# A change to a kernel

A Trainium2 kernel in raw Bass. Each change is traced through the code before it is run; then its result is given, and at the end why.

## The inputs

From the reference program:

~~~python
D_MODEL = 1024
BATCH = 1
SEQ = 1024
DEPTH = 1
DEC_BATCH = 8
DEC_SEQ = 8
PAST_LEN = 2048
PAGE_SIZE = 128
D_MIX = D_MODEL
N_HEADS_ATT = 8
HEAD_DIM_ATT = (D_MIX // 2) // N_HEADS_ATT
ATT_W = N_HEADS_ATT * HEAD_DIM_ATT
N_IDX_HEADS = 4
IDX_DIM = 64
TOP_K_MAX = 256
Q_BLOCK = 128
N_HEADS_GDN = 4
HEAD_DIM_K = 128
HEAD_DIM_V = (D_MIX - ATT_W) // N_HEADS_GDN
GDN_K = N_HEADS_GDN * HEAD_DIM_K
GDN_V = N_HEADS_GDN * HEAD_DIM_V
CONV_W = 4
CONV_CH = 2 * GDN_K + GDN_V
CHUNK = 64
D_FF = 4 * D_MODEL
EPS = 1e-6
SPLIT_SIZES = (ATT_W, ATT_W, ATT_W, N_IDX_HEADS * IDX_DIM, IDX_DIM, N_IDX_HEADS,
               CONV_CH, N_HEADS_GDN, N_HEADS_GDN, GDN_V)
N_IN = 3 * ATT_W + N_IDX_HEADS * IDX_DIM + IDX_DIM + N_IDX_HEADS + CONV_CH + 2 * N_HEADS_GDN + GDN_V
kernel_name = 'hybrid_dsa_gated_deltanet_step'
_drawn_inputs = setup_inputs
def setup_inputs(seed: int = 0) -> dict:
    key = jax.random.key(seed)
    ks = jax.random.split(key, 24)
    f32 = jnp.float32
    nrm = lambda k, shape, s: jax.random.normal(k, shape, f32) * s
    n_pages = PAST_LEN // PAGE_SIZE
    n_used = DEC_BATCH * n_pages
    n_phys = n_used + n_used // 4
    perm = jax.random.permutation(ks[0], n_phys).astype(jnp.int32)
    page_table = perm[:n_used].reshape(DEC_BATCH, n_pages)
    dt = jnp.exp(jax.random.uniform(ks[1], (DEPTH, N_HEADS_GDN), f32, math.log(1e-3), math.log(1e-1)))
    dt_bias = dt + jnp.log(-jnp.expm1(-dt))
    a_log = jnp.log(jax.random.uniform(ks[2], (DEPTH, N_HEADS_GDN), f32, 1.0, 16.0))
    return {
        'x_prompt': nrm(ks[3], (BATCH, SEQ, D_MODEL), 1.0),
        'x_sample': nrm(ks[4], (DEC_BATCH, DEC_SEQ, D_MODEL), 1.0),
        'cache_k': nrm(ks[5], (DEPTH, n_phys, PAGE_SIZE, N_HEADS_ATT, HEAD_DIM_ATT), 1.0),
        'cache_v': nrm(ks[6], (DEPTH, n_phys, PAGE_SIZE, N_HEADS_ATT, HEAD_DIM_ATT), 1.0),
        'cache_kidx': nrm(ks[7], (DEPTH, n_phys, PAGE_SIZE, IDX_DIM), 1.0),
        'state_ssm': nrm(ks[8], (DEPTH, DEC_BATCH, N_HEADS_GDN, HEAD_DIM_K, HEAD_DIM_V), HEAD_DIM_K ** -0.5),
        'state_conv': nrm(ks[9], (DEPTH, DEC_BATCH, CONV_W - 1, CONV_CH), 1.0),
        'page_table': page_table,
        'norm_mix': 1.0 + nrm(ks[10], (DEPTH, D_MODEL), 0.02),
        'w_in': nrm(ks[11], (DEPTH, D_MODEL, N_IN), D_MODEL ** -0.5),
        'conv_w': nrm(ks[12], (DEPTH, CONV_W, CONV_CH), CONV_W ** -0.5),
        'a_log': a_log,
        'dt_bias': dt_bias,
        'norm_gdn_out': 1.0 + nrm(ks[13], (DEPTH, HEAD_DIM_V), 0.02),
        'w_out': nrm(ks[14], (DEPTH, D_MIX, D_MODEL), D_MIX ** -0.5),
        'norm_mlp': 1.0 + nrm(ks[15], (DEPTH, D_MODEL), 0.02),
        'w_up': nrm(ks[16], (DEPTH, D_MODEL, D_FF), D_MODEL ** -0.5),
        'w_down': nrm(ks[17], (DEPTH, D_FF, D_MODEL), D_FF ** -0.5),
        'norm_final': 1.0 + nrm(ks[18], (D_MODEL,), 0.02),
    }
def setup_inputs(seed=0):
    import zlib
    import numpy as np
    out = dict(_drawn_inputs(seed))
    spreads = {}
    factors = {'norm_gdn_out': 6.383, 'norm_mlp': 3.308, 'norm_final': 2.903}
    for name, (base, spread) in spreads.items():
        noise = np.random.default_rng([zlib.crc32(name.encode()), seed]).standard_normal(out[name].shape)
        drawn = base * np.exp(spread * noise) if base else spread * noise
        out[name] = __import__('jax').numpy.asarray(drawn.astype(out[name].dtype))
    for name, factor in factors.items():
        out[name] = (out[name] * factor).astype(out[name].dtype)
    return out
~~~

## The kernel

This version passes the check below. Parts that the changes do not touch are left out, as marked.

~~~python
from contextlib import ExitStack
import numpy as np
import concourse.bass as bass
from concourse import mybir
F32 = mybir.dt.float32
F32R = mybir.dt.float32r
BF16 = mybir.dt.bfloat16
I32 = mybir.dt.int32
ALU = mybir.AluOpType
ACT = mybir.ActivationFunctionType
AX_X = mybir.AxisListType.X
P = 128
D = 1024
KD = D // P
SEQ = 1024
NT = SEQ // P
DB, DS = 8, 8
NS = DB * DS
# ... lines 19 to 26 left out
G, DK = 4, 128
# ... lines 28 to 46 left out
HALF = P // 2
# ... lines 48 to 50 left out
def constants():
    r = np.arange(P)
    row, col = r[:, None], r[None, :]
# ... lines 54 to 61 left out
    half, hcol = row % HALF, np.arange(HALF)[None, :]
# ... lines 63 to 98 left out
    at, where = 0, {}
# ... lines 100 to 111 left out
        self.at = start
    def take(self, n):
        self.at += n
        return self.at - n
LASTING = 12053 - 256
STORES = ("kidx", "mix0", "mix1", "mix2", "mix3", "conv", "ssm", "y")
class Kernel:
    def __init__(self, nc, ctx, a):
        self.nc, self.ctx, self.a = nc, ctx, a
        self.in_use = []
        self.stored = {n: nc.alloc_semaphore(name=n + "_stored") for n in STORES}
# ... lines 123 to 134 left out
        self.banks = ctx.enter_context(nc.psum_tensor("banks", [P, 8 * 512], F32))
        self.psum = [self.banks[:, i * 512:(i + 1) * 512] for i in range(8)]
# ... lines 137 to 156 left out
        self.psC = self.view(m.take(CC), CC)
# ... lines 158 to 172 left out
    def view(self, at, *dims):
        n = int(np.prod(dims))
        lo, hi, of = ((0, LASTING, self.arena) if at < LASTING else (LASTING, self.split, self.work) if at < self.split
                      else (self.split, self.words, self.upper))
        assert at + n <= hi, (at, n)
        ap = of[:, at - lo:at - lo + n]
        if len(dims) == 2:
            ap = ap.rearrange("p (a b) -> p a b", a=dims[0])
        if len(dims) == 3:
            ap = ap.rearrange("p (a b c) -> p a b c", a=dims[0], b=dims[1])
        return ap
# ... lines 184 to 196 left out
    def sem(self, name):
        self.in_use.append(self.nc.alloc_semaphore(name=name))
        return self.in_use[-1]
# ... lines 200 to 228 left out
        rows, sc = self.scores[i]
# ... lines 230 to 233 left out
        rows, sc = self.scores[i]
# ... lines 235 to 243 left out
        rows = self.scores[tiles[0]][0]
# ... lines 245 to 250 left out
        part = slice(tiles[0], tiles[-1] + 1)
        rows = self.scores[tiles[0]][0]
# ... lines 253 to 267 left out
        rows, sc = self.scores[i]
# ... lines 269 to 279 left out
        rows, _ = self.scores[i]
# ... lines 281 to 301 left out
        part, rows = slice(tiles[0], tiles[-1] + 1), self.scores[tiles[0]][0]
# ... lines 303 to 306 left out
        rows, sc = self.scores[i]
# ... lines 308 to 315 left out
        for at in range(0, w, step):
# ... lines 317 to 335 left out
    tiles = [("ki", 0, OFF_KI, DI + NI + 2 * G)] + [("qi", f, OFF_QI + f * P, P) for f in range(2)]
# ... lines 337 to 345 left out
def stage_mixer_projection(k):
    nc, a = k.nc, k.a
    tiles = front_tiles()
    NF = len(tiles)
    NB = 3
# ... lines 351 to 459 left out
    def load_pages(q, x):
        half, g, bb = x // 8, x // 4 % 2, x % 4
# ... lines 462 to 467 left out
    with nc.Block() as block:
        @block.sync
        def _(sp):
            w = a["w_in"][0].rearrange("(k p) n -> p k n", p=P)
            ident_at, ident_w = CONST_AT["ident"]
            sp.dma_start(k.c["ident"], a["const"][:, ident_at:ident_at + ident_w]).then_inc(ident_landed, 16)
# ... lines 474 to 512 left out
        def _(pool):
# ... lines 514 to 522 left out
            def low(n):
                pool.wait_ge(w_hi, n + 1)
                cols = tiles[n][3]
                pool.tensor_tensor(k.fw_lo[:, n % 2, :, 0:cols], raw[:, :, 0:cols], k.fw_hi[:, n % 2, :, 0:cols], ALU.subtract).then_inc(w_lo, 1)
# ... lines 527 to 530 left out
            for t in range(NX):
                r = rows_of(t)
                for half in range(2):
                    part, cols = slice(4 * half, 4 * half + 4), slice(t * P, t * P + r)
                    pool.wait_ge(rounded, 2 * t + half + 1)
                    pool.tensor_tensor(k.f_lo[:, part, cols], tmp[t % 2][half][:, :, 0:r], k.f_hi[:, part, cols], ALU.subtract).then_inc(rest, 1)
# ... lines 537 to 563 left out
        def _(pe):
# ... lines 565 to 578 left out
            def turn(n, j):
# ... lines 580 to 585 left out
                bank = k.psum[NB]
# ... lines 587 to 694 left out
        def _(act):
# ... lines 696 to 704 left out
            def keep(n, j):
# ... lines 706 to 708 left out
                bank = k.psum[s % NB]
                act.wait_ge(made, s + 1)
                if kind == "c":
                    if j == 0:
# ... lines 713 to 719 left out
                        act.activation(xc[:, f, 0:CW - 1], k.eps.to_broadcast([P, CW - 1]), ACT.Copy, scale=0.0).then_inc(kept, 1)
                    if j < 2:
                        act.copy(xc[:, f, CW - 1 + at:CW - 1 + at + w], bank[:, 0:w]).then_inc(kept, 1)
                    else:
                        act.copy(xc[:, f, CW - 1 + at:CW - 1 + SEQ], bank[:, 0:SEQ - at]).then_inc(kept, 1)
                        act.copy(smp[n % 2], bank[:, SEQ - at:w]).then_inc(kept, 1)
                elif kind == "qi":
                    act.copy(qiT[:, f, at:at + w], bank[:, 0:w]).then_inc(kept, 1)
# ... lines 728 to 737 left out
            def keep_turned(n, j):
# ... lines 739 to 742 left out
                bank = k.psum[NB]
                if kind == "ki" and j < 2:
                    act.copy(k.kiwi[:, 4 * j:4 * j + 4, :], bank[:, 0:4 * cols].rearrange("p (t c) -> p t c", t=4)).then_inc(turn_kept, 1)
                elif kind == "ki":
                    act.copy(k.psI[0:NS, IX_KI:IX_KI + DI], bank[0:NS, 0:DI]).then_inc(turn_kept, 1)
                    act.copy(k.psI[0:NS, IX_WI:IX_W], bank[0:NS, DI:cols]).then_inc(turn_kept, 1)
                elif j < 2:
                    if j == 0 and n - 2 >= 0 and tiles[n - 2][0] in TURNED:
                        act.wait_ge(out_t[n % 2], 16 * t_sent(n - 2))
                    act.copy(stage_t[n % 2][:, 4 * j:4 * j + 4, :].rearrange("p t c -> p (t c)"), bank[:, :]).then_inc(turn_kept, 1)
                else:
                    dst = {"qi": k.psI, "q": k.psA, "k": k.psA[:, AW:], "v": k.psA[:, 2 * AW:], "z": k.psZ, "c": k.psC}[kind]
                    act.copy(dst[0:NS, f * P:(f + 1) * P], bank[0:NS, 0:P]).then_inc(turn_kept, 1)
            def relu(i):
                t, c, w, f = items[i]
                for par in range(2):
                    bank = k.psum[4 + 2 * (i % 2) + par]
                    act.wait_ge(p_made, 2 * i + par + 1)
                    act.activation(bank[:, 0:w], bank[:, 0:w], ACT.Relu).then_inc(p_relued, 1)
# ... lines 762 to 795 left out
            def high_x(t):
                r = rows_of(t)
                for half in range(2):
                    act.wait_ge(x_kept, 2 * t + half + 1)
                    act.copy(k.f_hi[:, 4 * half:4 * half + 4, t * P:t * P + r], tmp[t % 2][half][:, :, 0:r]).then_inc(rounded, 1)
# ... lines 801 to 840 left out
        def _(dve):
            def sum_heads(i):
# ... lines 843 to 852 left out
                if f == 1 and c + w == (t + 1) * P:
                    own = k.scP[t][:, t * P:(t + 1) * P]
                    dve.wait_ge(p_summed, 2 * i + 2)
                    dve.tensor_tensor(own, own, k.c["score_causal"], ALU.add).then_inc(masked, 1)
# ... lines 857 to 862 left out
            def sample_lay():
# ... lines 864 to 867 left out
                for g in range(2):
                    at = (NI + 1) * NS + g * NI
                    dve.tensor_tensor(w_pick[g], k.psum[7][:, at:at + NI], k.c["head_ix"], ALU.mult).then_inc(s_prep, 1)
# ... lines 871 to 881 left out
            def sample_drain(half):
                dve.wait_ge(s_summed, 4 * (half + 1))
# ... lines 884 to 902 left out
            def keep_x(t):
# ... lines 904 to 909 left out
                for half in range(2):
                    src = k.psum[4 + 2 * (t % 2) + half][:, :].rearrange("p (f n) -> p f n", f=4)[:, :, 0:r]
                    g = k.g_mix[:, 4 * half:4 * half + 4].unsqueeze(2).to_broadcast([P, 4, r])
                    dve.tensor_tensor(tmp[t % 2][half][:, :, 0:r], src, g, ALU.mult).then_inc(x_kept, 1)
# ... lines 914 to 920 left out
            dve.tensor_copy(k.b["ident"], k.c["ident"])
# ... lines 922 to 996 left out
def stage_conv(k):
# ... lines 998 to 1002 left out
    k.gates = k.view(m.take(4 * n_all * G), 4, n_all * G)
# ... lines 1004 to 1014 left out
    landed, out_sem = k.sem("cv_landed"), k.stored["conv"]
    turned, tails, laid = k.sem("cv_turned"), k.sem("cv_tails"), k.sem("cv_laid")
# ... lines 1017 to 1020 left out
    class Steps:
# ... lines 1022 to 1032 left out
        def sync(sp):
# ... lines 1034 to 1036 left out
            for b in range(DB):
                sp.dma_start(a["new_conv_sample"][0, b], k.psC[b * DS + DS - CW + 1:(b + 1) * DS, :]).then_inc(out_sem, 16)
            sp.dma_start(a["new_k_sample"][0].rearrange("b t h d -> (b t) (h d)"), k.psA[0:NS, AW:2 * AW]).then_inc(out_sem, 16)
            sp.dma_start(a["new_v_sample"][0].rearrange("b t h d -> (b t) (h d)"), k.psA[0:NS, 2 * AW:3 * AW]).then_inc(out_sem, 16)
            sp.wait_ge(tails, 3)
            sp.dma_start(a["new_conv_prompt"][0, 0], tail[0:CW - 1, :]).then_inc(out_sem, 16)
            sp.wait_ge(z_landed, 16)
            sp.wait_ge(out_sem, 16 * (DB + 3))
# ... lines 1045 to 1083 left out
        def vector(dve):
# ... lines 1085 to 1090 left out
            dve.tensor_tensor(w[0], ab[:, :, 0:G], k.a_row[:, G:2 * G].unsqueeze(1).to_broadcast([P, n_all, G]), ALU.add).then_inc(gate_v, 1)
            dve.wait_ge(turned, 1)
            dve.tensor_copy(xs[:, :, 0:CW - 1], k.psum[3][:, 0:CF * DB * (CW - 1)].rearrange("p (f j) -> p f j", j=CW - 1)).then_inc(laid, 1)
            for i in range(2):
                dve.tensor_copy(xs[:, i * 6 * DB:(i + 1) * 6 * DB, CW - 1:], k.psum[4 + i][:, 0:6 * NS].rearrange("p (f j) -> p f j", j=DS)).then_inc(laid, 1)
            dve.wait_ge(laid, 3)
# ... lines 1097 to 1125 left out
class Lengths:
# ... lines 1127 to 1131 left out
        self.rows = self.KEY_ROW + 2 * G
# ... lines 1133 to 1136 left out
        self.wide = k.view(m.take(512), 512)
        self.size, self.log_size, self.inverse, self.root = (k.view(m.take(self.n), NT + 1, G) for _ in range(4))
        assert m.at <= k.words
        self.sample_bank, self.bank, self.turned_bank = k.psum[5], k.psum[6], k.psum[7]
# ... lines 1141 to 1143 left out
        rows = self.turned_bank[:, 0:4 * self.rows].rearrange("p (i r) -> p i r", i=4)[:, :, part * self.KEY_ROW:part * self.KEY_ROW + 2 * G]
# ... lines 1145 to 1151 left out
        for part in range(2):
# ... lines 1153 to 1160 left out
        row = self.prompt[n][1]
# ... lines 1162 to 1166 left out
    def copy(self, dve):
        dve.wait_ge(self.summed, len(self.prompt))
        dve.tensor_copy(self.wide[0:self.rows, :], self.bank[0:self.rows, :]).then_inc(self.copied, 1)
# ... lines 1170 to 1180 left out
def stage_l2norm(k, gates):
    nc = k.nc
    L = k.lengths
    with nc.Block() as block:
# ... lines 1185 to 1207 left out
        def _(dve):
# ... lines 1209 to 1211 left out
            gates.vector_last(dve)
def stage_gates(k):
    m = Map(k.free_at)
    RING = 4
    k.KD, k.AQ = [], []
# ... lines 1217 to 1219 left out
    k.temp_at = (m.take(SLOT_WORDS), k.hT_at)
    k.S0_at = m.take(DB * G * DK)
    k.sq_at = m.take(512)
    k.S_at = m.take(2 * 512)
    k.junk_at = m.take(G * DK // 2)
# ... lines 1225 to 1227 left out
    k.uS = k.view(m.take(512), G, P)
    k.decay_sum, k.gcb, k.ngc, k.egc, k.ebc, k.ekd, k.egl, k.gl, k.t1, k.bnk, k.eps_q = (k.view(m.take(n), NT + 1, G) for _ in range(11))
    L = k.lengths
    k.gb = k.view(m.take(DB * G), DB, G)
# ... lines 1232 to 1241 stand in the diff
        @staticmethod
        def tensor(pe):
            gf = flat(g)
            pe.matmul(k.psum[0][:, 0:np_], k.c["tri"], gf[:, 0:np_], start=True, stop=True)
            pe.matmul(k.psum[0][:, np_:n], k.c["tri_s"], gf[:, np_:n], start=True, stop=True)
            pe.matmul(k.psum[1][:, 0:np_], k.c["ones"], gf[:, 0:np_], start=True, stop=True)
# ... lines 1248 to 1253 stand in the diff
                              g[0:NS, NT:NT + 1, :].to_broadcast([NS, DB, G]), ALU.mult).then_inc(base, 1)
# ... lines 1255 to 1260 stand in the diff
            dve.tensor_tensor(flat(k.t1), flat(k.gl), flat(k.decay_sum), ALU.subtract).then_inc(diff, 1)
            dve.wait_ge(L.turned, 1)
            dve.tensor_scalar(L.size[:, 0:NT, :].rearrange("p (j i) h -> p j i h", j=2), L.of(1), EPS, None, ALU.add).then_inc(sized, 1)
            dve.tensor_scalar(k.eps_q[:, 0:NT, :].rearrange("p (j i) h -> p j i h", j=2), L.of(0), EPS, EPS * DK, ALU.add, ALU.mult)
            dve.wait_ge(L.summed_s, 2)
            dve.tensor_scalar(L.size[:, NT, :], L.of_sample(1), EPS, None, ALU.add).then_inc(sized, 1)
            dve.tensor_scalar(k.eps_q[:, NT, :], L.of_sample(0), EPS, EPS * DK, ALU.add, ALU.mult)
            dve.wait_ge(sized, 2)
            dve.reciprocal(L.inverse, L.size).then_inc(inverted, 1)
            dve.wait_ge(inverted, 1)
# ... lines 1271 to 1276 stand in the diff
            dve.tensor_tensor(flat(k.bnk), flat(beta), flat(L.root), ALU.mult)
            dve.wait_ge(done, 1)
            dve.wait_ge(inverted, 2)
            dve.tensor_tensor(flat(k.ebc), flat(k.egc), flat(L.inverse), ALU.mult)
        @staticmethod
        def scalar(act):
# ... lines 1283 to 1285 left out
            act.activation(flat(k.egc), flat(k.decay_sum), ACT.Exp).then_inc(done, 1)
# ... lines 1287 to 1290 left out
            act.activation(k.eglS, k.psum[2][:, 0:DB * G], ACT.Exp)
    return Steps
PAIRS = [(0, 1), (2, 3), (4, 5), (6, 7), (8,)]
SLOT_WORDS = 5 * 512 + 2 * G * HALF + G * HALF
def stage_chunks(k):
    nc, a = k.nc, k.a
    S = 2
    t_at = [Map(at) for at in k.temp_at]
# ... lines 1299 to 1305 stand in the diff
     solved, left) = (k.sems("ch_" + n, S) for n in names)
    decayed, low_made, cleared = k.sems("ch_decayed", S), k.sems("ch_low_made", S), k.sem("ch_cleared")
    IN_HALF = LEVELS - 1
    levels = lambda t: IN_HALF if t < NT else S_LEVELS
    halves = lambda t: [(slice(i * HALF, (i + 1) * HALF), slice(i * HALF, (i + 1) * HALF)) for i in range(2 if t < NT else 1)]
    a_half, b_half = slice(0, HALF), slice(HALF, P)
    mix = k.view(k.hT_at, KD, TOK)
    z = k.view(k.z_at, NT, G, DK)
    zS = k.psZ[0:NS, :].rearrange("p (h d) -> p h d", h=G)
    S0 = k.view(k.S0_at, DB * G, DK)
    m = Map(k.S_at)
    St = [k.view(m.take(512), G, DK) for _ in range(2)]
    junk = k.view(k.junk_at, G * DK // 2).bitcast(BF16)
    vnew = [k.view(t_at[1].take(512), G, DK) for _ in range(2)]
# ... lines 1320 to 1327 stand in the diff
    names = ("ws", "qs", "vnew", "av", "kv", "state", "fade", "out", "sq", "sum", "root", "inv", "gated", "turned", "kept")
    (ws, qs, vn, av, kv, state, fade, outs, sqd, sm, root, inv, gated, o_turned, o_kept) = (k.sem("sc_" + n) for n in names)
    landed, out_sem = k.sem("sc_landed"), k.stored["ssm"]
    k.early_landed = k.sem("sc_early_landed")
    m = Map(k.free_at + (NT + 1) * 512)
    k.early_q, k.early_k = (k.view(m.take(4 * 2 * P), 4, 2 * P) for _ in range(2))
# ... lines 1334 to 1339 stand in the diff
    def bank(s, i, r):
        return k.psum[4 * s + i].rearrange("p (h n) -> p h n", h=G)[0:r, :, 0:r]
    def half_bank(s, i):
        return k.psum[4 * s + i].rearrange("p (h n) -> p h n", n=HALF)
    with nc.Block() as block:
        @block.sync
        def _(sp):
            sp.dma_start(S0, a["state_ssm"][0].rearrange("b h k v -> k (b h) v")).then_inc(landed, 16)
            sp.wait_ge(solved[0], LAST + 1)
            sp.wait_ge(av, NT)
            cols = slice(0, 2 * P)
            sp.dma_start(k.early_q, a["q_T"].rearrange("(f p) n -> p f n", p=P)[:, :, cols]).then_inc(k.early_landed, 16)
            sp.dma_start(k.early_k, a["k_T"].rearrange("(f p) n -> p f n", p=P)[:, :, cols]).then_inc(k.early_landed, 16)
            rows = a["new_v_prompt"][0, 0].rearrange("t h d -> t (h d)").rearrange("(t p) n -> p t n", p=P)
# ... lines 1354 to 1362 stand in the diff
                pe.wait_ge(state, t + 1)
                pe.wait_ge(left[t % 2], 2 * (t // 2 + 1))
                for h in range(G):
                    last = pe.matmul(heads(k.psum[WS])[:, h, :], gdn_view(k, t, 1)[:, h, :], St[t % 2][:, h, :], start=True, stop=True)
                last.then_inc(ws, 1)
            def step(t):
                pe.wait_ge(vn, t + 1)
                if t >= 2:
                    pe.wait_ge(o_kept, t - 1)
                for h in range(G):
                    last = pe.matmul(heads(k.psum[KV])[:, h, :], k.KD[t][:, h, :], vnew[t % 2][:, h, :], start=True, stop=True)
# ... lines 1374 to 1376 left out
                for h in range(G):
                    last = pe.matmul(heads(k.psum[AV])[:, h, :], k.AQ[t][:, h, :], vnew[t % 2][:, h, :], start=True, stop=True)
                last.then_inc(av, 1)
                for h in range(G):
                    last = pe.matmul(heads(k.psum[QS])[:, h, :], gdn_view(k, t, 0)[:, h, :], St[t % 2][:, h, :], start=True, stop=True)
                last.then_inc(qs, 1)
            def turn(t):
                r = rows_of(t)
                src = o[t % 2] if t < NT else oS
# ... lines 1386 to 1389 left out
                for h in range(G):
                    last = pe.transpose(k.psum[KV][:, h * P:h * P + r], src[0:r, h, :], k.c["ident"][0:r, 0:r])
                last.then_inc(o_turned, 1)
            def unit(u):
                part, h = units[u]
# ... lines 1395 to 1405 stand in the diff
                    return
# ... lines 1407 to 1413 left out
            for i, pair in enumerate(PAIRS):
                for s, t in enumerate(pair):
# ... lines 1416 to 1420 left out
                    for part, b in ((1, 0), (2, 1)):
                        for h in range(G):
# ... lines 1423 to 1431 stand in the diff
                    r = rows_of(t)
                    pe.wait_ge(kept[s], i + 1)
                    kT, qT = gdn_view(k, t, 1), gdn_view(k, t, 0)
                    for h in range(G):
                        pe.matmul(bank(s, 0, r)[:, h, :], kT[:, h, :], kT[:, h, :], start=True, stop=True)
                    for h in range(G):
                        last = pe.matmul(bank(s, 1, r)[:, h, :], kT[:, h, :], qT[:, h, :], start=True, stop=True)
                    last.then_inc(gram[s], 1)
                for l in range(IN_HALF):
                    for s, t in enumerate(pair):
# ... lines 1442 to 1447 left out
                        for h in range(G):
                            for rows, cols in halves(t):
                                right = ZM[s][rows, h, :] if l else k.c["ident"][rows, cols]
# ... lines 1451 to 1464 left out
                        last.then_inc(y_made[s], 1)
# ... lines 1466 to 1472 stand in the diff
                        pe.wait_ge(lower[s], i + 1)
# ... lines 1474 to 1483 left out
                for s, t in enumerate(pair):
# ... lines 1485 to 1494 left out
                        pe.matmul(k.psum[4 * s + 2][0:r, h * P:(h + 1) * P], full[s][0:r, h, 0:r], vb[s][0:r, h, :], start=True, stop=True)
# ... lines 1496 to 1505 stand in the diff
            pe.wait_ge(vn, NT + 1)
            pe.wait_ge(outs, NT)
            for h in range(G):
                last = pe.matmul(k.psum[AV][0:NS, h * DK:(h + 1) * DK], k.AQ[NT][0:NS, h, 0:NS], k.uS[0:NS, h, :], start=True, stop=True)
            last.then_inc(av, 1)
            pe.wait_ge(vm_sem, 1)
            for n in range(2 * G):
# ... lines 1513 to 1520 stand in the diff
            def fade_state(t):
# ... lines 1522 to 1527 left out
            def keep_output(t):
                r = rows_of(t)
                act.wait_ge(o_turned, t + 1)
                act.copy(mix[:, KD // 2:KD, t * P:t * P + r], heads(k.psum[KV])[:, :, 0:r]).then_inc(o_kept, 1)
            def squares(t):
# ... lines 1533 to 1535 left out
                for h in range(G):
                    last = act.activation(junk[:, h * DK:(h + 1) * DK], o[t % 2][:, h, :], ACT.Square, accum_out=stat[:, 0, t * G + h:t * G + h + 1])
# ... lines 1538 to 1583 left out
            n = slice(NT * G, (NT + 1) * G)
            act.wait_ge(o_steps, 4)
# ... lines 1586 to 1588 left out
        def _(pool):
            for i, pair in enumerate(PAIRS):
                for s, t in enumerate(pair):
                    r = rows_of(t)
                    ident, low = (k.b[n][0:r, :] for n in ("ident_half", "first_low"))
                    wide = lambda x, n: x.unsqueeze(1).to_broadcast([n, G, HALF])
# ... lines 1595 to 1599 left out
                    for half, (rows, cols) in enumerate(halves(t)):
                        pool.tensor_tensor(TG[s][rows, :, 0:HALF], Lm[s][rows, :, cols], wide(low[rows], HALF), ALU.mult).then_inc(low_made[s], 1)
                        pool.wait_ge(low_made[s], 3 * i + half + 1)
# ... lines 1603 to 1608 stand in the diff
            def new_values(t):
                dve.wait_ge(ws, t + 1)
                if t >= 2:
                    dve.wait_ge(av, t - 1)
                dve.tensor_tensor(vnew[t % 2], gdn_view(k, t, 2), heads(k.psum[WS]), ALU.subtract).then_inc(vn, 1)
            def new_state(t):
# ... lines 1615 to 1617 left out
                dve.tensor_tensor(new, new, heads(k.psum[KV]), ALU.add).then_inc(state, 1)
            def output(t):
# ... lines 1620 to 1623 left out
                dve.tensor_tensor(o[t % 2], heads(k.psum[QS]), k.egc[:, t, :].unsqueeze(2).to_broadcast([P, G, DK]), ALU.mult).then_inc(o_steps_p, 1)
                dve.wait_ge(o_steps_p, t + 1)
                dve.tensor_tensor(o[t % 2], o[t % 2], heads(k.psum[AV]), ALU.add).then_inc(outs, 1)
            def sizes(i):
                cols = slice(2 * (i - 1) * G, 2 * i * G)
                dve.wait_ge(sqd, 2 * i)
                eps_q = k.eps_q[:, 2 * (i - 1):2 * i, :].rearrange("p t h -> p (t h)")
                dve.scalar_tensor_tensor(out=stat[:, 0, cols], in0=stat[:, 0, cols], scalar=1.0 / DK, in1=eps_q,
                                         op0=ALU.mult, op1=ALU.add).then_inc(sm, 1)
            def inverses(i):
                cols = slice(2 * (i - 1) * G, 2 * i * G)
# ... lines 1635 to 1641 left out
                last.then_inc(gated, 1)
            def mask(u):
# ... lines 1644 to 1654 stand in the diff
            for s in range(S):
                dve.memset(full[s][HALF:P, :, 0:HALF], 0.0).then_inc(cleared, 1)
            for i, pair in enumerate(PAIRS):
# ... lines 1658 to 1668 stand in the diff
                    kk, vv = (k.psum[4 * s + b][0:r, :].rearrange("p (h n) -> p h n", h=G) for b in (0, 1))
                    dve.wait_ge(turned[s], i + 1)
                    if i:
                        dve.wait_ge(solved[s], i)
                    dve.tensor_tensor(kbe[s][0:r], kk, wide(k.ebc), ALU.mult)
                    dve.tensor_tensor(k.KD[t][0:r], kk, wide(k.ekd), ALU.mult)
                    dve.tensor_tensor(vb[s][0:r], vv, wide(k.bnk), ALU.mult).then_inc(kept[s], 1)
# ... lines 1676 to 1678 left out
                for s, t in enumerate(pair):
# ... lines 1680 to 1683 left out
                    dve.tensor_tensor(L, bank(s, 0, r), L, ALU.mult)
                    dve.tensor_tensor(A, bank(s, 1, r), A, ALU.mult).then_inc(built[s], 1)
                for l in range(IN_HALF):
                    for s, t in enumerate(pair):
# ... lines 1688 to 1695 left out
                        else:
                            ident = k.b["ident_half"][0:r, :].unsqueeze(1).to_broadcast([r, G, HALF])
                            last.then_inc(first[s], 1)
                            dve.wait_ge(first[s], i + 1)
                            dve.tensor_tensor(ZM[s][0:r, 0:G, :], X[s][0:r], ident, ALU.add).then_inc(grown[s], 1)
                    for s, t in enumerate(pair):
# ... lines 1702 to 1710 left out
                        else:
                            low, up = a_half, b_half
                            dve.tensor_tensor(full[s][up, :, up], ZM[s][up, 0:G, :], y[up, 0:G, :], ALU.add).then_inc(lower[s], 1)
                            dve.tensor_tensor(ZM[s][low, G:2 * G, :], ZM[s][low, G:2 * G, :], y[low, G:2 * G, :], ALU.add)
# ... lines 1715 to 1721 stand in the diff
                        if i >= 2:
                            gate(first_step - 1)
# ... lines 1724 to 1729 left out
                        new_state(first_step + 1)
                    if 0 < i < LAST and l == 4:
# ... lines 1732 to 1738 stand in the diff
                mask(u)
            sizes(LAST)
            inverses(LAST)
            gate(NT - 2)
# ... lines 1743 to 1756 stand in the diff
            dve.wait_ge(o_steps, 1)
            dve.tensor_tensor(oS[0:NS], oS[0:NS], heads(k.psum[AV])[0:NS], ALU.add).then_inc(o_steps, 1)
            dve.wait_ge(o_steps, 2)
            dve.tensor_tensor(sqS[0:NS], oS[0:NS], oS[0:NS], ALU.mult).then_inc(o_steps, 1)
            dve.wait_ge(o_steps, 3)
            dve.reduce_sum(stat[0:NS, 0, n], sqS[0:NS], AX_X).then_inc(inv, 1)
            dve.tensor_tensor(oS[0:NS], oS[0:NS], zS, ALU.mult)
# ... lines 1764 to 1776 stand in the diff
            dve.wait_ge(root, LAST + 1)
            dve.reciprocal(stat[0:NS, 2, n], stat[0:NS, 1, n]).then_inc(inv, 1)
            dve.wait_ge(inv, LAST + 2)
            dve.tensor_tensor(oS[0:NS], oS[0:NS], wide(stat[0:NS, 2, n]), ALU.mult).then_inc(gated, 1)
# ... lines 1781 to 1785 left out
class PageStream:
    def __init__(self, k):
        self.k = k
        self.units = [(it, c, b2) for it in range(DB // 2) for c in range(NPG // 4) for b2 in range(2)]
# ... lines 1790 to 1809 left out
def stage_prompt_attention(k):
# ... lines 1811 to 1822 left out
    wide = [k.psC[:, i * P:(i + 1) * P] for i in range(2)]
# ... lines 1824 to 1833 left out
    laid, scores, maxed, lowered, exped, inverted, widened, turned, kept_v, kept_a, made, out = (k.sem("pa_" + n) for n in names)
# ... lines 1835 to 1847 left out
    with nc.Block() as block:
# ... lines 1849 to 1862 left out
        def _(pool):
            pool.memset(second[:, 0:P], 0.0).then_inc(laid, 1)
            pool.tensor_copy(second[:, P:2 * P], k.b["attn_causal"]).then_inc(laid, 1)
# ... lines 1866 to 1870 left out
        def _(pe):
# ... lines 1872 to 1889 left out
            def turn(n):
# ... lines 1891 to 1904 left out
                pe.transpose(k.psum[bank_of(at)][:, 0:P], wide[n % 2], k.c["ident"]).then_inc(turned, 1)
# ... lines 1906 to 1958 left out
        def _(dve):
            def maxes(n):
                t = items[n][0]
                w = (t + 1) * P
                mask = k.b["attn_causal"] if t == 0 else second if t == 1 else k.maskP[t]
                if n == 0:
                    dve.wait_ge(laid, 2)
# ... lines 1966 to 1973 left out
            def widen(n):
# ... lines 1975 to 1979 left out
                dve.tensor_copy(wide[n % 2].rearrange("p (h d) -> p h d", h=2), inv[:, n, :].unsqueeze(2).to_broadcast([P, 2, HD])).then_inc(widened, 1)
# ... lines 1981 to 2004 left out
def stage_sample_attention(k):
# ... lines 2006 to 2012 left out
    S = [k.view(m.take(LS), LS) for _ in range(2)]
# ... lines 2014 to 2023 left out
    (zero, prep_pe, prep, k_turned, kept_a, kept_v, qk, scores, copied, maxed, exped, inverted, p_turned,
     p_kept, v_used, out, out_kept, o_turned, laid) = (k.sem("sa_" + n) for n in names)
    loads = k.stream.units
    PG = NCH + 1
    with nc.Block() as block:
# ... lines 2029 to 2045 left out
        def _(pe):
# ... lines 2047 to 2063 left out
            def products(m):
                it, c = m // NCH, m % NCH
                i = it * (NCH + 1) + c
                bank = k.psum[4 + i % 2]
# ... lines 2068 to 2077 left out
            def new_keys(it):
                i = it * (NCH + 1) + NCH
                bank = k.psum[4 + i % 2]
# ... lines 2081 to 2088 left out
            def turn_weights(it, g):
                n = it * PG + g
                if g == 0:
                    pe.wait_ge(exped, it + 1)
                    if it:
                        pe.wait_ge(laid, 8 * it)
# ... lines 2095 to 2186 left out
        def _(dve):
# ... lines 2188 to 2202 left out
            def lay_output(it):
                dve.wait_ge(o_turned, it + 1)
                for h in range(H):
# ... lines 2206 to 2208 left out
                    dve.tensor_copy(dst, src).then_inc(laid, 1)
# ... lines 2210 to 2243 left out
def stage_output_projection(k):
# ... lines 2245 to 2272 left out
    with (nc.sbuf_tensor("op_raw", [P, RING, D], F32) as raw, nc.sbuf_tensor("op_w_hi", [P, RING, D], F32R) as whi,
# ... lines 2274 to 2317 left out
        def _(act):
# ... lines 2319 to 2336 left out
            for g in range(NG + 1):
                for f in range(KD):
# ... lines 2339 to 2345 left out
                    if g and f in keep_at:
                        t = GT * (g - 1) + keep_at[f]
                        r = rows_of(t)
                        for half in range(2):
                            act.wait_ge(kept, 2 * t + half + 1)
                            act.copy(k.h_hi[:, 4 * half:4 * half + 4, t * P:t * P + r], tmp[half][:, :, 0:r]).then_inc(rounded, 1)
        @block.vector
        def _(dve):
            def rest_of_rows(n):
                dve.wait_ge(w_hi, n + 1)
                dve.tensor_tensor(wlo[:, n % RING, :], raw[:, n % RING, :], whi[:, n % RING, :], ALU.subtract).then_inc(w_lo, 1)
            def rest_of_mix(f):
                dve.wait_ge(mix_hi, f + 1)
                dve.tensor_tensor(k.h_lo[:, f, :], mix[:, f, :], k.h_hi[:, f, :], ALU.subtract).then_inc(mix_lo, 1)
# ... lines 2360 to 2367 left out
            def keep(t):
# ... lines 2369 to 2372 left out
                for half in range(2):
# ... lines 2374 to 2376 left out
                    dve.tensor_tensor(tmp[half][:, :, 0:r], src, g, ALU.mult).then_inc(kept, 1)
                for half in range(2):
                    part, cols = slice(4 * half, 4 * half + 4), slice(t * P, t * P + r)
                    dve.wait_ge(rounded, 2 * t + half + 1)
                    dve.tensor_tensor(k.h_lo[:, part, cols], tmp[half][:, :, 0:r], k.h_hi[:, part, cols], ALU.subtract).then_inc(rest, 1)
# ... lines 2382 to 2403 left out
def stage_mlp(k):
# ... lines 2405 to 2421 left out
    with ExitStack() as ctx:
# ... lines 2423 to 2461 left out
        def _(pe):
            for kind, f in steps:
                if kind == "up":
                    pe.wait_ge(up_lo, f + 1)
                    for j, (at, w) in enumerate(pieces):
# ... lines 2467 to 2469 left out
                        bank = k.psum[n % 4]
# ... lines 2471 to 2477 left out
                for t in range(NT + 1):
                    r = rows_of(t)
                    for i in range(2):
# ... lines 2481 to 2483 left out
                        for e in (2 * f, 2 * f + 1):
                            cols, half = slice(t * P, t * P + r), slice(i * 512, (i + 1) * 512)
# ... lines 2486 to 2533 left out
        def _(dve):
            def rest_up(f):
                dve.wait_ge(up_hi, f + 1)
                dve.tensor_tensor(ulo[:, f % 2], raw_up[:, f % 2], uhi[:, f % 2], ALU.subtract).then_inc(up_lo, 1)
            def rest_down(n):
                dve.wait_ge(down_hi, n + 1)
                dve.tensor_tensor(dlo[:, n % 2, :], raw_down[:, n % 2, :], dhi[:, n % 2, :], ALU.subtract).then_inc(down_lo, 1)
# ... lines 2541 to 2549 left out
            def rest_hidden(f, j):
                at, w = pieces[j]
                dve.wait_ge(hid_hi, 3 * f + j + 1)
                dve.tensor_tensor(hlo[:, f % 3, at:at + w], tmp[:, j, 0:w], hhi[:, f % 3, at:at + w], ALU.subtract).then_inc(hid_lo, 1)
# ... lines 2554 to 2640 left out
~~~

## The check

Each version is built for the chip and then run in the instruction-level simulator with its race detector on. The run must end, and the outputs must be finite and agree with the reference within bounds. A version can fail by a data race, a semaphore race, a deadlock, NaN or inf, wrong values, a read of memory that it has not written, or a refusal by the build. The simulator fills memory that was never written with NaN and refuses most reads of bytes that still belong to an earlier tile.

## Change 1, to the kernel above

~~~diff
--- before.py
+++ after.py
@@ -1232,10 +1232,13 @@
     k.eglS = k.view(m.take(DB * G), DB * G)
     k.o_at = m.take(512)
     k.stat_at = m.take(3 * n)
+    COPY = HALF + n
+    k.decay_rows, decay_wide = k.view(m.take(P), P), k.view(m.take(COPY), COPY)
     assert m.at <= k.split, m.at
     g, beta, lnb = (k.gates[:, i, :].rearrange("p (t h) -> p t h", h=G) for i in range(3))
     summed, base, diff, done = k.sem("gt_summed"), k.sem("gt_base"), k.sem("gt_diff"), k.sem("gt_exp")
     logged, sized, inverted = k.sem("gt_logged"), k.sem("gt_sized"), k.sem("gt_inverted")
+    laid, rows_turned = k.sem("gt_rows_laid"), k.sem("gt_rows_turned")
     np_ = NT * G
     flat = lambda x: x.rearrange("p t h -> p (t h)")
     class Steps:
@@ -1248,6 +1251,8 @@
             pe.matmul(k.psum[1][:, np_:n], k.c["block_s"], gf[:, np_:n], start=True, stop=True)
             pe.wait_ge(base, 1)
             pe.matmul(k.psum[2][:, 0:DB * G], k.c["ones"][0:NS, :], k.gb[0:NS].rearrange("p b h -> p (b h)"), start=True, stop=True).then_inc(summed, 1)
+            pe.wait_ge(laid, 3)
+            pe.transpose(k.psum[0][0:COPY, P:2 * P], decay_wide, k.c["ident"]).then_inc(rows_turned, 1)
         @staticmethod
         def vector(dve):
             dve.tensor_tensor(k.gb[0:NS], k.c["in_batch"][0:NS].unsqueeze(2).to_broadcast([NS, DB, G]),
@@ -1255,6 +1260,10 @@
             dve.wait_ge(summed, 1)
             dve.tensor_copy(flat(k.decay_sum), k.psum[0][:, 0:n]).then_inc(base, 1)
             dve.tensor_copy(flat(k.gl), k.psum[1][:, 0:n]).then_inc(base, 1)
+            dve.memset(decay_wide, 0.0).then_inc(laid, 1)
+            dve.wait_ge(laid, 1)
+            for at in (0, HALF):
+                dve.tensor_copy(decay_wide[:, at:at + n], k.psum[0][:, 0:n]).then_inc(laid, 1)
             dve.wait_ge(base, 3)
             dve.tensor_tensor(flat(k.gcb), flat(k.decay_sum), flat(lnb), ALU.add).then_inc(diff, 1)
             dve.tensor_scalar(flat(k.ngc), flat(k.decay_sum), -1.0, None, ALU.mult).then_inc(diff, 1)
@@ -1271,6 +1280,8 @@
             dve.tensor_tensor(flat(L.inverse), flat(L.inverse), flat(beta), ALU.mult).then_inc(inverted, 1)
         @staticmethod
         def vector_last(dve):
+            dve.wait_ge(rows_turned, 1)
+            dve.tensor_copy(k.decay_rows[0:COPY, :], k.psum[0][0:COPY, P:2 * P])
             dve.wait_ge(logged, 2)
             dve.wait_ge(diff, 1)
             dve.tensor_tensor(flat(k.gcb), flat(k.gcb), flat(L.log_size), ALU.subtract)
@@ -1299,7 +1310,7 @@
     kbe, vb, Lm, TG, full = ([k.view(m.take(512), G, P) for m in t_at] for _ in range(5))
     ZM = [k.view(m.take(512), 2 * G, HALF) for m in t_at]
     X = [k.view(m.take(256), G, HALF) for m in t_at]
-    g = k.gates[:, 0, :].rearrange("p (t h) -> p t h", h=G)
+    ROWS = (NT + 1) * G
     names = ("spread", "turned", "decay", "kept", "gram", "built", "first", "x_made", "masked", "y_made", "grown", "lower", "crossed",
              "solved", "left")
     (spread, turned, decay, kept, gram, built, first, x_made, masked, y_made, grown, lower, crossed,
@@ -1320,8 +1331,8 @@
     assert t_at[1].at <= k.hT_at + KD // 2 * TOK
     o = [k.kiwi.rearrange("p t c -> p (t c)")[:, 0:512].rearrange("p (h d) -> p h d", h=G),
          k.psC[:, 0:512].rearrange("p (h d) -> p h d", h=G)]
-    state_mask = [k.psC[:, 512:1024], k.psC[:, 1024:1536], k.view(k.temp_at[1], 512)]
-    vnm = k.view(k.temp_at[1], G, DB * DK)
+    state_mask = [k.psC[:, 512:1024], k.psC[:, 1024:1536], k.view(k.temp_at[1] + G * 512, 512), k.view(k.temp_at[1] + (G + 1) * 512, 512)]
+    vnm = k.view(k.temp_at[1], G, DB // 2 * DK)
     oS, sqS = k.view(k.o_at, G, DK), k.view(k.sq_at, G, DK)
     stat = k.view(k.stat_at, 3, (NT + 1) * G)
     units = [(part, h) for part in (0, 1) for h in range(G)]
@@ -1334,6 +1345,7 @@
     k.early_v = k.view(m.take(2 * AW), 2, AW)
     mask_sem, with_state, vm_sem, kvS, addS, fadeS = (k.sem("sc_" + n) for n in ("mask", "with_state", "vmask", "kvS", "addS", "fadeS"))
     o_steps = k.sem("sc_sample_output")
+    S0v = S0.rearrange("p (b h) v -> p b h v", h=G)
     heads = lambda b: b.rearrange("p (h n) -> p h n", h=G)
     WS, QS, KV, AV, Q_STATE, K_STATE = 1, 3, 5, 7, 6, 4
     LAST = len(PAIRS) - 1
@@ -1354,9 +1366,10 @@
             sp.dma_start(k.early_v, rows[:, 0:2, :]).then_inc(k.early_landed, 16)
             sp.wait_ge(state, NT + 1)
             sp.dma_start(a["new_ssm_prompt"][0, 0].rearrange("h k v -> k h v"), St[NT % 2]).then_inc(out_sem, 16)
-            sp.wait_ge(addS, 2 * G)
-            sp.dma_start(a["new_ssm_sample"][0].rearrange("b h k v -> k (b h) v"), S0).then_inc(out_sem, 16)
-            sp.wait_ge(out_sem, 32)
+            for h in range(G):
+                sp.wait_ge(addS, 2 * (h + 1))
+                sp.dma_start(a["new_ssm_sample"][0, :, h].rearrange("b k v -> k b v"), S0v[:, :, h, :]).then_inc(out_sem, 16)
+            sp.wait_ge(out_sem, 16 * (G + 1))
         @block.tensor
         def _(pe):
             def write_with_state(t):
@@ -1395,11 +1408,12 @@
                 if u == 0:
                     pe.wait_ge(landed, 16)
                     pe.wait_ge(left[1], 2 * LAST)
-                pe.wait_ge(mask_sem, u + 1)
+                pe.wait_ge(mask_sem, u + 2)
                 for b in range(DB):
-                    last = pe.matmul(k.psum[K_STATE if part else Q_STATE][0:NS, h * DK:(h + 1) * DK], state_mask[u % 3][:, b * NS:(b + 1) * NS],
-                                     S0[:, b * G + h, :], start=(b == 0), stop=(b == DB - 1))
-                last.then_inc(with_state, 1)
+                    for i in range(2):
+                        last = pe.matmul(k.psum[K_STATE if part else Q_STATE][i * NS:(i + 1) * NS, (h + i) * DK:(h + i + 1) * DK],
+                                         state_mask[(u + i) % 4][:, b * NS:(b + 1) * NS], S0[:, b * G + h + i, :], start=(b == 0), stop=(b == DB - 1))
+                last.then_inc(with_state, 2)
             def scan_part(i, l):
                 first_step = 2 * (i - 1)
                 if i == 0:
@@ -1423,9 +1437,10 @@
                             last = pe.transpose(k.psum[4 * s + b][0:r, h * P:(h + 1) * P], gdn_view(k, t, part)[:, h, :], k.c["ident"])
                     last.then_inc(turned[s], 1)
                     pe.wait_ge(spread[s], i + 1)
+                    for b, rows in ((2, slice(0, ROWS)), (3, slice(HALF, HALF + ROWS))):
+                        pe.matmul(bank(s, b, r), k.c["ones"][rows, 0:r], TG[s][rows, :, 0:r], start=True, stop=False)
                     for b, mask in ((2, "low_big"), (3, "up_big")):
                         mask = k.b[mask if t < NT else mask + "_s"][0:r, 0:r].unsqueeze(1).to_broadcast([r, G, r])
-                        pe.matmul(bank(s, b, r), k.c["ones"][0:r, 0:r], TG[s][0:r, :, 0:r], start=True, stop=False)
                         last = pe.matmul(bank(s, b, r), k.b["ident"][0:r, 0:r], mask, start=False, stop=True)
                     last.then_inc(decay[s], 1)
                 for s, t in enumerate(pair):
@@ -1466,7 +1481,8 @@
                     if i < LAST:
                         scan_part(i, l)
                     elif l < S_LEVELS:
-                        unit(l)
+                        if l < 2:
+                            unit(2 * l)
                         scan_part(i, l)
                 for s, t in enumerate(pair):
                     if t < NT:
@@ -1496,10 +1512,9 @@
                     for h in range(G):
                         last = pe.matmul(k.psum[4 * s + 3][:, h * P:h * P + r], kbe[s][0:r, h, :], full[s][0:r, h, 0:r], start=True, stop=True)
                     last.then_inc(solved[s], 1)
-            unit(3)
             pe.wait_ge(left[0], 2 * (LAST + 1))
             step(NT - 1)
-            for u in range(G, 2 * G):
+            for u in range(G, 2 * G, 2):
                 unit(u)
             turn(NT - 2)
             turn(NT - 1)
@@ -1513,8 +1528,8 @@
                 h, half = n // 2, n % 2
                 if n >= 4:
                     pe.wait_ge(addS, n - 3)
-                pe.matmul(k.psum[n % 4][:, :], k.KD[NT][0:NS, h, :], vnm[0:NS, h, half * 512:(half + 1) * 512],
-                          start=True, stop=True).then_inc(kvS, 1)
+                rows = slice(half * NS // 2, (half + 1) * NS // 2)
+                pe.matmul(k.psum[n % 4][:, :], k.KD[NT][rows, h, :], vnm[rows, h, :], start=True, stop=True).then_inc(kvS, 1)
             turn(NT)
         @block.scalar
         def _(act):
@@ -1603,6 +1618,12 @@
                     if i:
                         pool.wait_ge(solved[s], i)
                     pool.tensor_tensor(ZM[s][0:r, G:2 * G, :], TG[s][0:r, :, 0:HALF], wide(ident, r), ALU.add).then_inc(low_made[s], 1)
+            eg = k.eglS.rearrange("p (b h) -> p b h", h=G)
+            pool.wait_ge(with_state, len(units))
+            for n in range(2 * G):
+                h, half = n // 2, n % 2
+                part = S0v[:, 4 * half:4 * half + 4, h, :]
+                pool.tensor_tensor(part, part, eg[:, 4 * half:4 * half + 4, h].unsqueeze(2).to_broadcast([P, 4, DK]), ALU.mult).then_inc(fadeS, 1)
         @block.vector
         def _(dve):
             cm = k.b["columns"].rearrange("p (b n) -> p b n", b=DB)
@@ -1644,11 +1665,11 @@
                 part, h = units[u]
                 if u == 2:
                     dve.wait_ge(solved[1], LAST)
-                if u >= 3:
-                    dve.wait_ge(with_state, u - 2)
+                if u >= 4:
+                    dve.wait_ge(with_state, u - u % 2 - 2)
                 if u == G:
                     dve.wait_ge(left[0], 2 * (LAST + 1))
-                dve.tensor_tensor(state_mask[u % 3].rearrange("p (b n) -> p b n", b=DB), cm,
+                dve.tensor_tensor(state_mask[u % 4].rearrange("p (b n) -> p b n", b=DB), cm,
                                   gdn_view(k, NT, part)[:, h, :].unsqueeze(1).to_broadcast([P, DB, NS]), ALU.mult).then_inc(mask_sem, 1)
             o_steps_p = k.sem("sc_prompt_output")
             dve.memset(St[0], 0.0).then_inc(state, 1)
@@ -1658,11 +1679,12 @@
                 first_step = 2 * (i - 1)
                 for s, t in enumerate(pair):
                     r = rows_of(t)
-                    tri = k.c["tri" if t < NT else "tri_s"][0:r, 0:r].unsqueeze(1).to_broadcast([r, G, r])
+                    line = k.decay_rows[0:HALF + ROWS, 0:r].unsqueeze(1).to_broadcast([HALF + ROWS, G, r])
+                    own = k.b["ident_half"][0:HALF + ROWS, t * G:(t + 1) * G].unsqueeze(2).to_broadcast([HALF + ROWS, G, r])
                     if i:
                         dve.wait_ge(decay[s], i)
                         dve.wait_ge(low_made[s], 3 * i)
-                    dve.tensor_tensor(TG[s][0:r, :, 0:r], tri, g[0:r, t, :].unsqueeze(2).to_broadcast([r, G, r]), ALU.mult).then_inc(spread[s], 1)
+                    dve.tensor_tensor(TG[s][0:HALF + ROWS, :, 0:r], line, own, ALU.mult).then_inc(spread[s], 1)
                 for s, t in enumerate(pair):
                     r = rows_of(t)
                     wide = lambda x: x[0:r, t, :].unsqueeze(2).to_broadcast([r, G, P])
@@ -1715,7 +1737,7 @@
                             dve.tensor_tensor(full[s][low, :, low], ZM[s][low, 0:G, :], y[low, 0:G, :], ALU.add).then_inc(grown[s], 1)
                     if i == LAST and l < S_LEVELS:
                         if l == 0:
-                            for u in range(3):
+                            for u in range(4):
                                 mask(u)
                     if i and l == 0:
                         new_values(first_step)
@@ -1732,7 +1754,6 @@
                         output(first_step + 1)
                 if 0 < i < LAST:
                     sizes(i)
-            mask(3)
             new_state(NT - 1)
             output(NT - 1)
             for u in range(G, 2 * G):
@@ -1743,14 +1764,24 @@
             gate(NT - 1)
             wide = lambda x: x.unsqueeze(2).to_broadcast([NS, G, DK])
             dve.wait_ge(with_state, len(units))
-            dve.tensor_tensor(k.uS[0:NS], k.uS[0:NS], heads(k.psum[K_STATE])[0:NS], ALU.subtract).then_inc(vn, 1)
-            dve.tensor_tensor(oS[0:NS], heads(k.psum[Q_STATE])[0:NS], wide(k.egc[0:NS, NT, :]), ALU.mult).then_inc(o_steps, 1)
+            two = lambda x: x.rearrange("p (a i) d -> p a i d", i=2)
+            for i in range(2):
+                rows = slice(i * NS, (i + 1) * NS)
+                own = two(k.uS[0:NS])[:, :, i, :]
+                last = dve.tensor_tensor(own, own, two(heads(k.psum[K_STATE]))[rows, :, i, :], ALU.subtract)
+            last.then_inc(vn, 1)
+            fading = k.egc[0:NS, NT, :].rearrange("p (a i) -> p a i", i=2)
+            for i in range(2):
+                rows = slice(i * NS, (i + 1) * NS)
+                last = dve.tensor_tensor(two(oS[0:NS])[:, :, i, :], two(heads(k.psum[Q_STATE]))[rows, :, i, :],
+                                         fading[:, :, i:i + 1].to_broadcast([NS, G // 2, DK]), ALU.mult)
+            last.then_inc(o_steps, 1)
             dve.wait_ge(vn, NT + 1)
             dve.wait_ge(av, NT)
             for h in range(G):
-                last = dve.tensor_tensor(vnm[0:NS, h, :].rearrange("p (b d) -> p b d", b=DB),
-                                         k.uS[0:NS, h, :].unsqueeze(1).to_broadcast([NS, DB, DK]),
-                                         k.c["in_batch"][0:NS].unsqueeze(2).to_broadcast([NS, DB, DK]), ALU.mult)
+                last = dve.tensor_tensor(vnm[0:NS, h, :].rearrange("p (b d) -> p b d", b=DB // 2),
+                                         k.uS[0:NS, h, :].unsqueeze(1).to_broadcast([NS, DB // 2, DK]),
+                                         k.c["head_ix"][0:NS].unsqueeze(2).to_broadcast([NS, DB // 2, DK]), ALU.mult)
             last.then_inc(vm_sem, 1)
             n = slice(NT * G, (NT + 1) * G)
             dve.wait_ge(av, NT + 1)
@@ -1764,13 +1795,10 @@
             dve.wait_ge(inv, LAST + 1)
             dve.scalar_tensor_tensor(out=stat[0:NS, 0, n], in0=stat[0:NS, 0, n], scalar=1.0 / DK, in1=k.eps_q[0:NS, NT, :],
                                      op0=ALU.mult, op1=ALU.add).then_inc(o_steps, 1)
-            S0v = S0.rearrange("p (b h) v -> p b h v", h=G)
-            eg = k.eglS.rearrange("p (b h) -> p b h", h=G)
             def new_sample_state(n):
                 h, half = n // 2, n % 2
                 part = S0v[:, 4 * half:4 * half + 4, h, :]
                 dve.wait_ge(kvS, n + 1)
-                dve.tensor_tensor(part, part, eg[:, 4 * half:4 * half + 4, h].unsqueeze(2).to_broadcast([P, 4, DK]), ALU.mult).then_inc(fadeS, 1)
                 dve.wait_ge(fadeS, n + 1)
                 dve.tensor_tensor(part, part, k.psum[n % 4].rearrange("p (b v) -> p b v", b=4), ALU.add).then_inc(addS, 1)
             new_sample_state(0)
~~~

### Trace

1. Hunks in order.
- Gates: adds `decay_rows` (128 words) and `decay_wide` (COPY = 64+36 = 100 words), with `laid` and `rows_turned`.
- Gates PE: a transpose into psum[0] columns 128:256. Gates DVE: a memset, two copies at columns 0 and 64, and in `vector_last` a copy to `decay_rows`.
- Chunks: `g` is replaced by `ROWS`=36. There are four `state_mask` slots, and `vnm` is halved. `S0v` moves up.
- SP: four sample-state DMAs. PE: `unit` covers two heads on 64-row column tiles, and the `ones` matmuls have K=36 at rows 0 and 64.
- PE calls units 0, 2, 4, 6. kvS matmuls have K=32. Pool takes over the fade.
- DVE: new mask waits, new TG product, split K_STATE/Q_STATE reads, and `vnm` through `head_ix`.

2. Does the gates wait deadlock? DVE's first operation gives base=1. PE needs only that to reach `summed`. DVE then passes `wait_ge(summed, 1)` and runs the memset (laid 1) and two copies (2, 3) with no further PE need. PE's `wait_ge(laid, 3)` therefore clears. `base` still totals 3, so `wait_ge(base, 3)` holds.

3. Is decay_wide fully written? The memset covers all 100 columns and `wait_ge(laid, 1)` precedes the copies at 0:36 and 64:100. All 128 partitions come from psum[0][:, 0:n], which both `tri` matmuls write. The transpose is [128,100] into [100,128] fp32, in unused columns of bank 0. DVE's reads of that bank finish before laid=3, since VectorE is strict FIFO, and DVE reads again only after `rows_turned`. The start flag clears bits and not data. Lengths uses banks 5 to 7. ACT lines 1283 to 1285 are left out.

4. Space: 228 more words under `assert m.at <= k.split`. `split` is not printed, so no total can be formed.

5. Does the new spread give the same decay? Old: ones^T @ (tri*g) = cumulative sum at column j. New: `decay_rows[t*4+h, j]` is that sum from psum[0]. `own` takes ident_half columns 4t..4t+3, which is 1 at rows 4t+h and 64+4t+h. For t=0 rows 0..3 and 64..67; t=3 rows 12..15 and 76..79; t=8 rows 32..35 and 96..99. Contraction over 0:36 or 64:100 yields the one row on every output partition. `tri_s` was already used for columns 32:36. The numbers match.

6. Are the K=36 operands legal? `ones[64:100, 0:r]` and `TG[64:100]` share start partition 64. The Trainium skill warns against different row tiles in one bank at the same time: row tile 0 writes bank 2 and the tile at 64 writes bank 3. The mask matmul on each bank uses rows 0:r, covering row group 0. In bank 3 it follows the row-64 tile: for r=128 it needs those rows as well. For t=8, r=64, the bank-2 mask uses rows 0:64, then the bank-3 mask uses rows 0:64 after `ones` at rows 64:100. Could these two overlap in bank 3? The bank-2 mask matmul on the same row group sits between them with 256 columns. The bank-3 `ones` matmul was issued before it and matmuls complete in program order, so it ends no later than the bank-2 mask. The bank-3 mask then streams through the same row group after that one. On the issue order shown this closes.

7. TG reuse: for t=8 the write reaches rows 64..99 of TG[0], formerly only 0:64. Its waits `decay[0]>=4` and `low_made[0]>=12` are the kind that guarded the 128-row writes of earlier pairs, and name the PE and Pool readers of pair 3.

8. Map of slot 1: kbe 0, vb 512, Lm 1024, TG 1536, full 2048, ZM 2560, X 3072 to 3328. vnm is 4*512 = 2048 words, 0 to 2048. state_mask[2] is 2048 to 2560 (full[1]) and [3] is 2560 to 3072 (ZM[1]). No overlap with vnm. mask(2) waits `solved[1]>=4`, after which full[1] and ZM[1] of pair 3 are consumed. mask(3) follows it on DVE.

9. Mask and unit counts. Masks 0..3 give mask_sem 4. unit(0) needs 2 and gives with_state 2; unit(2) needs 4 and gives 4. mask(4) and (5) wait for 2 (slots 0, 1, read by unit 0); mask(6) and (7) wait for 4. unit(4) needs 6, unit(6) needs 8, final with_state 8 = len(units). unit(2) sits at l=1 and unit(3) is gone; mask(3) now runs at l=0. `new_state(NT-1)` precedes mask(4), and PE's `step(NT-1)` precedes unit(4), so no cycle appears.

10. `then_inc(with_state, 2)`: the skill gives compute increments as 1, whereas every printed compute increment before this was 1. Would the build refuse 2? No printed rule of the builder says so, and an increment amount is already an argument. This stays a small risk. The increment sits on the last matmul, and matmuls complete in program order, so it covers both heads.

11. Two interleaved groups in one bank: i=0 writes partitions 0:64, i=1 partitions 64:128. The zero region is bank × written quadrants, so each start clears only its own. Later heads clear bits of finished columns, not data. Column tiles may share a bank.

12. DVE reads psum[4][64:128] against uS[0:64]. One input is PSUM, so the two-SBUF quadrant rule does not apply. Shapes: own [64,2,128], PSUM [64,2,128], fading [64,2,1] broadcast. Even heads come from rows 0:64, odd from 64:128, matching unit.

13. vnm: is head_ix[r,b] = ((r//8)%4 == b)? Its definition is left out. It multiplies NI=4 columns in `sample_lay`, for two groups of four batches, 128 rows each = 4 batches × 4 heads × 8 tokens. With batch outermost, head is (row//8)%4, the pattern needed; head outermost would break it. The shape 4 fits DB//2. Given that, rows 0:32 pick batches 0..3 and rows 32:64 pick 4..7, matching `part`. K=32 at starts 0 and 32 is legal, both operands sharing the start.

14. Fade on Pool: `wait_ge(with_state, 8)` follows every PE read of S0. SBUF only. Increment n+1 finishes part n, and DVE waits `fadeS, n+1` before adding. Parts are disjoint. eglS is from an earlier block.

15. Output DMAs: head h waits addS 2(h+1), both halves in order. DVE then touches only later heads. out_sem totals 16*5, only the full count is awaited.

16. Nothing printed fails. The riskiest new access is `state_mask[3]` over ZM[1], closed by `dve.wait_ge(solved[1], LAST)`. Residual doubts are head_ix, the split and the increment of 2. The forecast is a pass.

Verdict before the run: it passes the check (chance of passing: 80 in 100).

### Result

The version failed with a data race.

~~~text
PsumBankConflict: PSUM bank conflict (core 0): PE WRITE(banks) and the earlier PE WRITE(banks) both use PSUM bank 3, partitions 0-31, and nothing orders them: the earlier instruction is PE instruction #4072 and engine PE is only synchronized with PE instructions through #4054. PSUM collision: two Tensor Engine matmuls from different row tiles (stationary operands at SBUF partitions 64 and 0, tiling mode 64x64) write the same PSUM bank quadrant (partitions 0-63 and 0-63) without ordering. The PE array runs different row tiles of one tiling mode concurrently; on trn2 this is NRT error 1004 (PSUM_COLLISION) at 4 or more fp32 columns per matmul and silently wrong sums at 1-2 columns.
Prior Instruction I-9358 :  PE Matmult out=[dt.float32@banks_set+1536:[[4096, 64], [128, 4], [1, 64]]] in=[dt.float32@upper_set+1389984:[[21504, 36], [128, 4], [1, 64]], dt.float32@arena_set+755136:[[11797, 36], [1, 64]]] start_tensor_calc=True stop_tensor_calc=False tile_size=(64, 64) tile_position=(64, 0) 
Current Instruction I-9360 :  PE Matmult out=[dt.float32@banks_set+1536:[[4096, 64], [128, 4], [1, 64]]] in=[dt.bfloat16@arena_set+4120:[[23594, 64], [0, 4], [1, 64]], dt.bfloat16@arena_set+2456:[[23594, 64], [1, 64]]] start_tensor_calc=False stop_tensor_calc=True tile_size=(64, 64) tile_position=(0, 0)  update:S[ch_decay0]++1
~~~

## Trying a fix

The message names two unordered PE writes to bank 3. Earlier I-9358, instruction #4072, is the `ones` matmul: start True, 36 rows from partition 64, 64 outputs, tile (64, 0). Current I-9360 is the `up_big_s` mask matmul: 64 rows, tile (0, 0), update `ch_decay0`. Both run in 64x64 mode, so this is t = NT. The change set it off with `slice(HALF, HALF + ROWS)` for bank 3. Step 6 relied on in-order completion and the bank-2 mask between; neither orders different row tiles. A repair can put both bank-3 writes on one row tile or add a wait. `TG` rows 0:36 hold the same sums as rows 64:100, so the sample tile can take them. `unit` varies only column tiles, and kvS keeps one row tile per bank; neither repeats the slip.

~~~diff
--- before.py
+++ after.py
@@ -1438,5 +1438,5 @@
                     last.then_inc(turned[s], 1)
                     pe.wait_ge(spread[s], i + 1)
-                    for b, rows in ((2, slice(0, ROWS)), (3, slice(HALF, HALF + ROWS))):
+                    for b, rows in ((2, slice(0, ROWS)), (3, slice(HALF, HALF + ROWS) if t < NT else slice(0, ROWS))):
                         pe.matmul(bank(s, b, r), k.c["ones"][rows, 0:r], TG[s][rows, :, 0:r], start=True, stop=False)
                     for b, mask in ((2, "low_big"), (3, "up_big")):
~~~

For t = NT, both `ones` matmuls and both mask matmuls now have stationary rows starting at 0 and 64 outputs, so every write to banks 2 and 3 here uses tile (0, 0) and queue order suffices. The prompt tiles keep their split, which ran before the message. Values, counts and space do not change. What remains is a hidden fault later on: `head_ix`, the two-head units, or Pool's fade. Those weigh moderately against a pass. Chance of passing: 83 in 100.

The patched version passed the check.

The run confirms that the bank 3 conflict is gone and that nothing else fails the check; the patched version was not run on a chip. The patch cures the fault, because both bank 3 writes of the last tile now use one row tile. It gives up, for that tile alone, the two row tiles of the `ones` products, and so their possible overlap. The printed lines show no second place to mend.

## Why change 1 failed

The deciding rule is in the message and in the Trainium skill's PSUM page: different row tiles of one tiling mode may not write one quadrant of one bank at the same time, and software must order them. Before change 1, both products used rows `0:r`, hence one row tile. For `t < NT` the mask product has K = 128, so it is a full-array tile in another mode.

The PSUM page reports error 1004 at four or more fp32 columns per matmul, and each of these writes 256, so an overlap here would be of that kind. Whether this pair overlaps on a chip, with one bank 2 product between, was not run.

The trace in hindsight. Step 6 went wrong. It found the exact pair and the row tile rule, then closed with "The bank-3 `ones` matmul was issued before it and matmuls complete in program order". That matmuls complete in program order does not keep two of them from writing the bank at once. The bank 2 mask product in between carries no semaphore; its timing was assumed to stand in for an ordering.

The printed shapes were enough: `slice(HALF, HALF + ROWS)` against `[0:r, 0:r]` with `r` = 64, both into `bank(s, 3, r)`.

Step 13 checked only that starts 0 and 32 are legal. It should have added that `k.psum[n % 4]` keeps each bank on one parity of `n`, hence one row tile. Step 10's increment of 2 and step 13's `head_ix` stand in the patched version, so neither was a fault under this check.

To carry over. When a change moves a short-K matmul to another start partition, compare its row tile and tiling mode with those of every other matmul into the same bank and quadrant that no wait orders against it, separately for the short last tile; across row tiles of one mode, TensorE queue order is not an ordering.
